# A change to a kernel

A Trainium2 kernel in raw Bass. Each change is traced through the code before it is run; then its result is given, and at the end why.

## The inputs

From the reference program:

~~~python
D_MODEL = 1024
BATCH = 1
SEQ = 512
DEPTH = 1
HEAD_DIM = 64
NSA_HEADS = 8
NSA_KV_HEADS = 2
NSA_REP = NSA_HEADS // NSA_KV_HEADS
CMP_LEN = 32
CMP_STRIDE = 16
CMP_HIDDEN = 256
SLC_LEN = 64
SLC_COUNT = 16
WINDOW = 512
DSA_HEADS = 8
KV_LATENT = 128
IDX_HEADS = 8
IDX_DIM = 64
IDX_TOPK_MAX = 256
N_HEADS_TOTAL = NSA_HEADS + DSA_HEADS
MIX_WIDTH = N_HEADS_TOTAL * HEAD_DIM
N_BUCKETS = 32
BUCKET_EXACT = 16
BUCKET_MAX_DIST = 128
N_EXPERTS = 32
TOP_K = 4
D_EXPERT = D_MODEL
SWIGLU_LIMIT = 7.0
SWIGLU_ALPHA = 1.702
MOE_BLOCK = 128
Q_BLOCK = 128
SLC_Q_BLOCK = 32
FORCE_SCORE = 1e4
LN_EPS = 1e-5
RMS_EPS = 1e-6
DEEPNORM_ALPHA = (2 * DEPTH) ** 0.25
DEEPNORM_BETA = (8 * DEPTH) ** -0.25
IN_COLS = sum(IN_SPLITS)
kernel_name = 'hybrid_nsa_dsa_moe_deepnorm_block'
~~~

The reference program's inputs, by name, type and shape:

~~~text
x: float32 [1, 512, 1024]
c: float32 [1, 1024]
w_ada: float32 [1, 1024, 6144]
b_ada: float32 [1, 6144]
w_in: float32 [1, 1024, 2528]
cmp_k_pos: float32 [1, 32, 64]
cmp_k_w1: float32 [1, 2048, 256]
cmp_k_w2: float32 [1, 256, 64]
cmp_v_pos: float32 [1, 32, 64]
cmp_v_w1: float32 [1, 2048, 256]
cmp_v_w2: float32 [1, 256, 64]
ckv_gain: float32 [1, 128]
kidx_gain: float32 [1, 64]
kidx_bias: float32 [1, 64]
w_uk: float32 [1, 8, 128, 64]
w_uv: float32 [1, 8, 128, 64]
nsa_out_gain: float32 [1, 512]
dsa_out_gain: float32 [1, 512]
rel_bias: float32 [32, 16]
w_out: float32 [1, 1024, 1024]
ln1_gain: float32 [1, 1024]
ln1_bias: float32 [1, 1024]
w_router: float32 [1, 1024, 32]
b_router: float32 [1, 32]
w_gate: float32 [1, 32, 1024, 1024]
b_gate: float32 [1, 32, 1024]
w_up: float32 [1, 32, 1024, 1024]
b_up: float32 [1, 32, 1024]
w_down: float32 [1, 32, 1024, 1024]
b_down: float32 [1, 32, 1024]
ln2_gain: float32 [1, 1024]
ln2_bias: float32 [1, 1024]
~~~

## The kernel

This version passes the check below. Parts that the changes do not touch are left out, as marked.

~~~python
import math
from contextlib import ExitStack
import concourse.bass as bass
import numpy as np
from concourse import mybir
T = 512
D = 1024
P = 128
QT = T // P
KC = D // P
DH = 64
NH = 8
# ... lines 13 to 39 left out
GT = 32
NX = 128
NXL = NX + 4
# ... lines 43 to 45 left out
FIRST_A, FIRST_B = 0, 1
# ... lines 47 to 49 left out
def build_layer(nc, a, out):
    f32, bf16, i32, u32 = mybir.dt.float32, mybir.dt.bfloat16, mybir.dt.int32, mybir.dt.uint32
    ALU, ACT, AX = mybir.AluOpType, mybir.ActivationFunctionType, mybir.AxisListType
    ds = bass.ds
    ctx = ExitStack()
    with ctx:
        def sb(name, shape, dt=f32):
            return ctx.enter_context(nc.sbuf_tensor(name, shape, dt))
        def sem(name):
            return ctx.enter_context(nc.semaphore(name))
        arena = sb("arena", [P, 48, D])
        ring = arena[:, 0:24, :]
        att = arena[:, 24:40, :].rearrange("p a b -> p (a b)")
        hT = arena[:, 40:44, :].rearrange("p a (c t) -> p (a c) t", t=T)
        pa = arena[:, 44:48, :].rearrange("p a b -> p (a b)")
        ringf = ring[:, :, :].rearrange("p a b -> p (a b)")
        hTf = hT[:, :, :].rearrange("p a b -> p (a b)")
        w_in = ringf[:, 0:KC * IN_COLS].rearrange("p (k n) -> p k n", k=KC)
        ada1 = att[:, :].rearrange("p (k n) -> p k n", k=KC)
        def part(first, *shape):
# ... lines 70 to 72 left out
            v = att[:, first:first + n]
# ... lines 74 to 121 left out
        wis = small[:, 204:236].rearrange("p (q n) -> p q n", q=QT)
        st = small[:, 236:260].rearrange("p (q n) -> p q n", q=QT)
        mv = small[:, 260:268].rearrange("p (q n) -> p q n", q=QT)
        ss4, rs4, rk4 = small[:, 268:272], small[:, 272:276], small[:, 276:280]
        usum, umin = small[:, 280:376], small[:, 376:472]
        rsum = small[:, 472:568]
        max8 = small[:, 568:576]
        cnt, need = small[:, 576:577], small[:, 577:578]
        kin = work.rearrange("p (q n) -> p q n", q=QT)
        w2 = ringf[:, 20224:20480].rearrange("p (s f d) -> p s f d", s=2, f=2)
        wukv = ringf[:, 20480:21504].rearrange("p (s h d) -> p s h d", s=2, h=NH)
        sel_s = ringf[:, 21504:23040].rearrange("p (q t) -> p q t", q=3)
        E_sb = ringf[0:16, 21504:21504 + EW]
        selm = ringf[:, 23040:23808].bitcast(bf16).rearrange("p (q t) -> p q t", q=3)
        ada_bias = ringf[:, 20480:21504].rearrange("p (u n) -> p u n", u=4)
        rst, msq, rtmp = small[:, 580:584], small[:, 584:588], small[:, 588:592]
        ones = ringf[:, 24096:24224]
        cone = ringf[:, 24320:24576].bitcast(bf16)
        banks = ctx.enter_context(nc.psum_tensor("banks", [P, 8, 512], f32))
        bank = [banks[:, n, :] for n in range(8)]
        YB = [(bank[m], bank[n]) for m, n in ((7, 0), (1, 2), (3, 4), (1, 2))]
        XB = [(bank[m], bank[n]) for m, n in ((4, 5), (6, 7), (2, 3), (4, 5))]
        e_d = nc.dram_tensor("bias_by_distance", (16, EW), f32).ap()
        w_out = ringf[:, 8192:16384].rearrange("p (k n) -> p k n", k=KC)
        ada_ring = [ringf[:, n * 4096:(n + 1) * 4096].rearrange("p (k n) -> p k n", k=KC) for n in range(4)]
# ... lines 147 to 153 stand in the diff
        h2T = [v.rearrange("p (k t) -> p k t", k=KC) for v in (ringf[:, 20480:21504], hTf[:, 0:1024], hTf[:, 1024:2048], ringf[:, 20480:21504])]
        ada_part = ringf[:, 22016:22784].rearrange("p (u n) -> p u n", u=3)
        w_rt = ringf[:, 23808:24064].rearrange("p (k e) -> p k e", k=KC)
        b_rt = ringf[:, 24064:24096]
        ms = master[:, :, :].rearrange("p a b -> p (a b)")
        cb = cbias[:, :, :].rearrange("p a b -> p (a b)")
        TG = cb[:, 0:198].bitcast(bf16).rearrange("p (q e n) -> p q e n", q=QT, n=3)
        posr = cb[:, 200:332].rearrange("p (q n) -> p q n", q=QT)
        moe_cst = cb[:, 332:365]
        iota4 = moe_cst[:, M_IOTA:M_IOTA + GT].unsqueeze(1).to_broadcast([P, 4, GT])
        TGk = cb[:, 365:377].bitcast(bf16).rearrange("p (q n) -> p q n", q=QT)
        ends_i = cb[:, 445:448].bitcast(i32)
        slot_tok, backv, warm = cb[:, 409:410], cb[:, 410:411], cb[:, 411:412]
        land_i, item_i = ([ms[:, 400 * v + c:400 * v + c + w].bitcast(i32) for v in range(2)] for c, w in ((0, NX + 2), (136, NXL)))
        perm_i, done_i, done7_i, base_i = ([ms[:, 400 * v + c:400 * v + c + NE].bitcast(i32) for v in range(2)] for c in (272, 304, 336, 368))
        G2 = cst[:, 256:512]
        lnst = misc[:, 768:816].rearrange("p (q n) -> p q n", q=QT)
        lnmv = misc[:, 816:824].rearrange("p (q n) -> p q n", q=QT)
        lnr = misc[:, 824:832].rearrange("p (n q) -> p n q", q=QT)
        val = misc[:, 832:840].rearrange("p (n v) -> p n v", v=2)
        held = misc[:, 840:846].rearrange("p (n v) -> p n v", v=2)
        idx_g, idx_s = misc[:, 846:847].bitcast(u32), misc[:, 847:848].bitcast(u32)
        lg, sel, eq4, cum4, ex4 = (ringf[:, 21504 + 128 * n:21632 + 128 * n].rearrange("p (q e) -> p q e", q=QT) for n in range(5))
        fresh = ringf[:, 23568:23696].rearrange("p (q e) -> p q e", q=QT)
        selb = ringf[:, 22144:22208].bitcast(bf16).rearrange("p (q e) -> p q e", q=QT)
        m8 = ringf[:, 22208:22240].rearrange("p (q n) -> p q n", q=QT)
        rsm = ringf[:, 22240:22272].rearrange("p (n q) -> p n q", q=QT)
        tc = ringf[0:NE, 22272:22272 + M_W - M_TIE]
        tie, thr = tc[:, 0:33], tc[:, M_THR - M_TIE:M_THR - M_TIE + 16]
        kth, parity = tc[:, M_K - M_TIE:M_K - M_TIE + NX], tc[:, M_PAR - M_TIE:M_PAR - M_TIE + NX]
        ecol = tc[:, M_E - M_TIE:M_E - M_TIE + 1]
        steps = ringf[0:NE, 22592:23120].rearrange("p (e k) -> p e k", k=16)
        n33, key = ringf[0:NE, 23120:23153], ringf[0:NE, 23160:23193]
        tA, tB, tC = (ringf[0:NE, 23200 + 32 * n:23232 + 32 * n] for n in range(3))
        ccol = [ringf[0:NE, 23296 + n:23297 + n] for n in range(24)]
        other_row, curve = (ringf[0:NE, 22592 + 64 * n:22624 + 64 * n] for n in range(2))
        gap_row, chosen_row, square_row, rises = (cst[0:NE, 512 + NE * n:544 + NE * n] for n in range(4))
        nearest, taken = misc[0:NE, 800:801], misc[0:NE, 801:802]
        second2, rest2, size2, place2, before2, start2, ending2, order2, start1, moved = (misc[0:NE, 802 + n:803 + n] for n in range(10))
        kth7, parity7 = (banks[0:NE, 7, 128 * n:128 * n + 128] for n in range(2))
        iota7 = banks[:, 7, 352:480]
        place7, part7, ident7 = (banks[0:NE, 7, 256 + NE * n:288 + NE * n] for n in range(3))
        size_row = cb[0:NE, 413:445]
        starts2 = misc[0:NE, 768:800]
        items2 = identb[0:NE, :]
        loads2, diag2 = (cb[0:NE, 377 + 16 * n:393 + 16 * n].bitcast(bf16) for n in range(2))
        cols2, one2 = cb[0:NE, 198:200].bitcast(bf16), cb[0:NE, 412:413].bitcast(bf16)
        trib = identb
        gcl = cst[:, 0:256]
        sig, ucl = (bank[n][:, 0:256] for n in (5, 6))
        yb, xg = (misc[:, 256 * n:256 * n + 256] for n in range(2))
        hTe = misc[:, 512:768].rearrange("p (k t) -> p k t", k=KC)
# ... lines 206 to 213 stand in the diff
        ft = ringf[:, 4096:8192].rearrange("p (q n) -> p q n", q=QT)
        ada_d = nc.dram_tensor("conditioning", (3, D), f32).ap()
        h2_d = nc.dram_tensor("moe_input", (4 * T, D // 4), f32).ap()
        acc_d = nc.dram_tensor("moe_output", (4 * T, D // 4), f32).ap()
        h2_rows = h2_d.rearrange("(t j) n -> t (j n)", j=4)
        acc_rows = acc_d.rearrange("(t j) n -> t (j n)", j=4)
        bias_d = nc.dram_tensor("expert_bias", (4 * NE, 768), f32).ap()
        bias_rows_d = bias_d.rearrange("(e j) n -> e j n", j=4)
        loads = {}
        def loaded(name):
            if name not in loads:
                loads[name] = sem("ld_" + name)
            return loads[name]
        chain_s = {k: sem("own_" + k) for k in ("dve", "act", "pool")}
        s_bias = sem("bias_table_ready")
        s_bias_sb = sem("bias_table_in_sbuf")
        s_silu = sem("silu_ready")
        s_xT = sem("xT_ready")
        s_ada = sem("ada_ready")
        s_adaT = sem("ada_columns_ready")
        s_hT = sem("hT_ready")
        s_proj = sem("proj_done")
        s_pev = [sem("proj_evac_dve"), sem("proj_evac_act")]
        s_nat = sem("norms_ready")
        s_sqrt = sem("sqrt_done")
# ... lines 239 to 253 left out
        s_relu = sem("relu_ready")
        s_isc = sem("index_score_used")
        s_S = sem("logits_done")
        s_ttr = sem("biased_ready")
        s_exp = sem("exp_ready")
        s_nrm = sem("probs_ready")
        s_T = sem("probs_transposed")
        s_Tev = sem("probsT_in_sbuf")
        s_PV = sem("pv_done")
        s_O, s_oev, s_sq = sem("pair_done"), sem("pair_in_sbuf"), sem("squares_ready")
        s_ss, s_rt, s_mix = sem("squares_summed"), sem("inverse_roots_ready"), sem("mix_ready")
        s_rb = sem("inverse_roots_spread")
        s_sel = sem("selection_ready")
        s_gT, s_gTev = sem("gelu_transposed"), sem("geluT_in_sbuf")
        s_cS, s_cSub, s_cExp, s_cN = sem("cmp_logits"), sem("cmp_shifted"), sem("cmp_exp"), sem("cmp_probs")
        s_cT, s_cTev = sem("cmp_T"), sem("cmp_T_in_sbuf")
        s_hTa, s_gsig, s_tab, s_idb = sem("hT_ready_act"), sem("gates_ready"), sem("table_row_ready"), sem("square_bf16_ready")
        s_quart, s_qev = sem("ada_quarters_done"), sem("ada_quarters_in_sbuf")
        s_y, s_yrd = sem("w_out_done"), sem("y_used")
        s_lv, s_lr, s_xh, s_h2, s_h2st = sem("ln_var"), sem("ln_root"), sem("xhat_ready"), sem("h2_ready"), [sem(f"h2_stored{n}") for n in range(2)]
        s_ab, s_x1 = sem("ln_rows_ready"), sem("x1_ready")
        s_rT, s_rTev, s_rl, s_rex, s_rnm = sem("h2_transposed"), sem("h2T_in_sbuf"), sem("router_logits"), sem("router_exp"), sem("router_max")
        s_selb, s_pos, s_tables = sem("selected_ready"), sem("positions_done"), sem("tables_ready")
        s_rows2, s_pos2 = sem("table_rows_ready"), sem("table_products_done")
        s_below = sem("rows_below_down_units_free")
# ... lines 279 to 285 stand in the diff
        s_gu, s_dn = sem("gate_up_slot_used"), sem("down_slot_used")
        s_oh, s_rtm, s_idx = sem("one_hot_ready"), sem("slots_done"), sem("slot_indices_ready")
        s_val, s_ws, s_ix = sem("slot_values_in_turn"), sem("slot_values_moved_on"), sem("scatter_indices_ready")
        s_g, s_sc = sem("gathered"), sem("scattered")
        s_xe = sem("rows_transposed")
        s_a, s_gdr, s_sig, s_urd = sem("gate_up_done"), sem("gate_read"), sem("sigmoid_ready"), sem("up_read")
        s_pr, s_act = sem("gated_ready"), sem("activations_ready")
        s_at, s_c, s_yb = sem("activations_transposed"), sem("down_done"), sem("y_weighted")
        s_al = [sem(f"moe_output{q}_loaded") for q in range(QT)]
        s_fo, s_out = sem("final_ready"), sem("stored")
        s_past, s_dpast = sem("pool_past_waits"), sem("dve_past_waits")
        proj = [(False, q, nat[:, q, :]) for q in range(QT)]
        proj += [(True, QI + P * j, qiT[:, j, :]) for j in range(4)]
        proj += [(True, KCC, kcT), (True, VCC, vcT), (True, KSC, ksT), (True, KWC, kwT)]
        proj += [(True, QN + P * j, qnT[:, j, :]) for j in range(4)]
        proj += [(True, QD + P * j, qdT[:, j, :]) for j in range(4)]
        NPJ = len(proj)
        def w_in_part(col):
            return 0 if col >= NAT else 1 if col >= QI else 4 if col >= QD else 2 if col >= KCC else 3
        def last_step(p):
            return 8 * p + 7 if p < 4 else 4 * p + 19
        def bias_rows(p):
            return (p, p + 4) if p < 4 else (2 * p, 2 * p + 1)
        def half_of(h):
            return slice(h * DH, (h + 1) * DH)
        def index_bank(n):
            return 4 if n % 2 == (n >= 8) else 6
        def pj_scale(i):
            return -0.125 if (i >= 12) else None
        def pj_wait(eng, i):
            if i < 8:
                eng.wait_ge(s_pev[i % 2], i // 2 + 1)
            else:
                eng.wait_ge(s_pev[1], i - 3)
        blocks = ExitStack()
        block = blocks.enter_context(nc.Block())
        @block.sync
        def _(sp):
# ... lines 324 to 330 stand in the diff
                load(f"ada{n // 2}", ada_half[n], a["w_ada"][0, :, c0:c0 + 512].rearrange("(k p) n -> p k n", p=P))
            load("cst", cst[:, :], a["k_cst"])
            load("tab", onehot, a["k_onehot"])
            load("tab", tab[0:N_BUCKETS, :], a["rel_bias"])
            with nc.allow_non_contiguous_dma(reason="small vectors with features on partitions"):
                load("bada", cT, a["c"].rearrange("b (k p) -> p (b k)", p=P))
                load("bada", badaT, a["b_ada"][:, 0:2 * D].rearrange("b (k p) -> p (b k)", p=P))
            load("x0", xn[:, 0, :], a["x"][0, 0:P, :])
            for part2 in range(4):
                load(f"ada{part2}", ada1[:, 2 * part2:2 * part2 + 2, :],
                     a["w_ada"][0, part2 * 256:(part2 + 1) * 256, 0:2 * D].rearrange("(k p) n -> p k n", p=P))
            for n, (src, dst, w) in enumerate(W_IN_MOVES):
                if n == 4:
                    load("x", xn[:, 1:QT, :], a["x"][0, P:T, :].rearrange("(q p) n -> p q n", p=P))
                load(f"w_in{w_in_part(dst)}", w_in[:, :, dst:dst + w],
                     a["w_in"][0, :, src:src + w].rearrange("(k p) n -> p k n", p=P))
            with nc.allow_non_contiguous_dma(reason="small vectors with features on partitions"):
                for s, n in enumerate(("cmp_k_pos", "cmp_v_pos")):
                    load("small", pos2[:, s, :], a[n][0].rearrange("(l p2) d -> (p2 d) l", p2=2))
                load("small", ckvg, a["ckv_gain"].rearrange("a p -> p a"))
                for half in range(2):
                    hs = slice(half * DH, (half + 1) * DH)
                    load("small", kig[hs], a["kidx_gain"].rearrange("a p -> p a"))
                    load("small", kib[hs], a["kidx_bias"].rearrange("a p -> p a"))
                for g in range(NG):
# ... lines 356 to 379 left out
            for s, src in enumerate((kcT, vcT)):
                for g in range(NG):
                    for lp in range(2):
                        sp.dma_start(X[lp * DH:(lp + 1) * DH, s, g, 0:T - 1],
                                     src[g * DH:(g + 1) * DH, lp:T - 1 + lp]).then_inc(s_X, 16)
            sp.wait_ge(s_proj, 12)
            for m in range(2):
                load("w1", w1[1][:, :, m, :], a["cmp_v_w1"][0].rearrange("(k m p) f -> p m k f", m=2, p=P)[:, m])
            sp.wait_ge(s_proj, NPJ)
            sp.wait_ge(s_cmp, 1)
            for n in range(4):
                ada_load(n)
            for n, c in enumerate((2, 4, 3, 5)):
                for j in range(4):
                    c0 = c * D + 256 * j
                    load("ada_bias", ada_bias[32 * j:32 * j + 32, n, :], a["b_ada"][:, c0:c0 + 256].to_broadcast([32, 256]))
            sp.wait_ge(s_sel, 3)
            load("w_rt", w_rt, a["w_router"][0].rearrange("(k p) n -> p k n", p=P))
            load("w_rt", b_rt, a["b_router"].to_broadcast([P, NE]))
            masters_after(0)
            sp.wait_ge(s_quart, 2)
            ada_load(4)
            ada_load(5)
            masters_after(1)
            sp.wait_ge(s_quart, 3)
            ada_load(6)
            ada_load(7)
# ... lines 407 to 418 stand in the diff
                sp.dma_start(arena[:, rows2, :], src).then_inc(s_wd[q] if ready is None else ready, 16)
            def bias_load(sem_, c0, c1, e, b):
                dst = brow[1:P:GT, b, c0:c1]
                if type(b) is not int:
                    dst = dst.rearrange("p a n -> p (a n)")
# ... lines 424 to 432 stand in the diff
            load("w_out", w_out[:, 4:8, :], a["w_out"][0, 512:1024, :].rearrange("(k p) n -> p k n", p=P))
            masters_after(3)
            sp.wait_ge(s_qev, 4)
            load("ada_d", ada_d.rearrange("u (j n) -> j u n", j=4), ada_part[0:P:32, :, :])
            sp.wait_ge(s_O, 4)
            for n, name in enumerate(("b_gate", "b_up", "b_down")):
                load("b_exp", bias_d[:, 256 * n:256 * n + 256], a[name][0].rearrange("e (j n) -> (e j) n", j=4))
            sp.wait_ge(loaded("ada_d"), 16)
            for n in range(3):
                row_load(n, ada_d[n:n + 1, :])
            row_load(3, a["ln1_gain"])
            row_load(4, a["ln1_bias"])
            masters_after(4)
            masters_after(5)
            sp.wait_ge(s_T, NS)
            load("x", x1, a["x"].rearrange("b (q p) n -> p (b q) n", p=P))
# ... lines 449 to 461 stand in the diff
                sp.wait_ge(s_x1, q + 1)
                sp.dma_start(acc_rows[q * P:(q + 1) * P, :], x1[:, q, :]).then_inc(s_zst, 16)
            rows_out(0)
            rows_out(1)
            rows_out(2)
            sp.wait_ge(s_idb, 2)
            load("cst", moe_cst, a["k_moe"][:, 0:M_TIE])
# ... lines 469 to 483 stand in the diff
            bias_load(s_bd, 512, 768, eB, 1)
            for n in range(2):
                sp.wait_ge(s_h2st[n], 32)
            sp.wait_ge(s_rT, QT)
            for q in (0, 1):
                down_load(q, eA, 0)
            for q in (0, 1):
                down_load(q, eB, 24, s_wdb)
            sp.wait_ge(s_zst, 16 * QT)
            for q in (2, 3):
                down_load(q, eB, 24, s_wdb)
            sp.wait_ge(s_below, 1)
            for q in (2, 3):
                down_load(q, eA, 0)
            sp.wait_ge(s_wdb, 64)
            for q in range(4):
                sp.wait_ge(s_wd[q], 16)
                sp.sem_inc(s_wd[q], 16)
            sp.wait_ge(s_tables, 1)
            n_items = sp.value_load(ends_i[0:1, 0:1], min_val=NE, max_val=NX)
# ... lines 504 to 523 stand in the diff
                for q in range(4):
                    if q == 3:
                        sp.wait_ge(s_c, done + 1)
                    elif q:
                        sp.wait_ge(s_dn, done * 3 + q)
                    sp.wait_ge(s_wd[q], x * 16)
                    down_load(q, e, first)
            with sp.Fori(2, CHOSEN_FIRST + 2) as x:
                reload(x, 0)
            sp.wait_ge(s_tables, 2)
            with sp.Fori(CHOSEN_FIRST + 2, NE) as x:
                reload(x, 1)
            sp.wait_ge(s_gu, n_items * 7)
            row_load(5, a["ln2_gain"])
            row_load(6, a["ln2_bias"])
            sp.wait_ge(s_sc, n_items * 16 + 32)
            for q in range(QT):
                sp.dma_start(acc[:, q, :], acc_rows[q * P:(q + 1) * P, :]).then_inc(s_al[q], 16)
            for q in range(QT):
                sp.wait_ge(s_fo, q + 1)
                sp.dma_start(out[0, q * P:(q + 1) * P, :], ft[:, q, :]).then_inc(s_out, 16)
            sp.wait_ge(s_out, 16 * QT)
        @block.gpsimd
        def _(pool):
            pool.wait_ge(loaded("cst"), 16)
# ... lines 549 to 564 left out
            def link(ins):
                own[0] += 1
                ins.then_inc(chain_s["pool"], 1)
                pool.wait_ge(chain_s["pool"], own[0])
            def squares(p):
                pool.wait_ge(s_oev, p + 1)
                n, first = p // 4, p % 4 == 0
                own_sq = sqs[n] if first else sq[:, 2 * n + 1, :]
                if first:
# ... lines 574 to 587 left out
            pool.wait_ge(loaded("rows"), 80)
# ... lines 589 to 606 left out
            def gather(ready, free):
                pool.wait_ge(s_idx, ready)
                if free is not None:
# ... lines 610 to 618 left out
            def scatter(moved, weighted, landed):
                pool.wait_ge(s_ix, moved)
                pool.wait_ge(s_yb, weighted)
                pool.wait_ge(s_sc, landed)
# ... lines 623 to 637 left out
            n_items = pool.value_load(ends_i[0:1, 0:1], min_val=NE, max_val=NX)
# ... lines 639 to 646 left out
        def _(pe):
# ... lines 648 to 658 left out
            def x_transposes(q):
                for k in range(KC):
# ... lines 661 to 665 left out
            for k in range(KC):
                if k % 2 == 0:
                    pe.wait_ge(loaded(f"ada{k // 2}"), 16)
                for c in range(4):
                    last = nc.tensor.matmul(bank[7][32 * c:32 * c + 32, :], siluc[:, k:k + 1].to_broadcast([P, 32]),
                                            ada1[:, k, c * 512:(c + 1) * 512], start=(k == 0), stop=(k == KC - 1))
# ... lines 672 to 745 left out
            for i, (tr, where, _dst) in enumerate(proj):
# ... lines 747 to 762 left out
                for k in range(KC):
                    if not tr:
                        last = nc.tensor.matmul(b[:, 0:NATW], hT[:, k, where * P:(where + 1) * P],
                                                w_in[:, k, NAT:NAT + NATW], start=(k == 0), stop=(k == KC - 1))
                        continue
                    last = nc.tensor.matmul(b[:, :], w_in[:, k, where:where + P], hT[:, k, :], start=(k == 0), stop=(k == KC - 1))
# ... lines 769 to 779 left out
            def quarters_part(i, m):
# ... lines 781 to 783 left out
                for k in (2 * m, 2 * m + 1):
                    for j in range(4):
                        last = nc.tensor.matmul(bank[7][32 * j:32 * j + 32, 0:256], siluc[:, k:k + 1].to_broadcast([P, 32]),
                                                ada_half[2 * i + j // 2][:, k, (j % 2) * 256:(j % 2 + 1) * 256],
                                                start=(k == 0), stop=(k == KC - 1))
# ... lines 789 to 810 left out
            def mixed(q, n, k0, k1):
                for k in range(k0, k1):
                    pe.wait_ge(s_mix, k + 1 if k >= 4 else 4)
                    last = nc.tensor.matmul(YB[q][n][:, :], mixT[:, k, q * P:(q + 1) * P], w_out[:, k, n * 512:(n + 1) * 512],
                                            start=(k == 0), stop=(k == KC - 1))
                if k1 == KC:
# ... lines 817 to 836 left out
            def logits(s):
# ... lines 838 to 840 left out
                if s == 32 and masked is False:
# ... lines 842 to 864 left out
            def outputs(s):
# ... lines 866 to 882 left out
                if p < 4 and s == last_step(p):
                    pe.wait_ge(s_cTev, 2)
                    rows32 = slice(CP * p, CP * p + CP)
# ... lines 886 to 905 left out
            for n in range(2):
                mixed(0, n, 4, KC)
            mixed(1, 1, 0, 4)
            for n in range(2):
                mixed(1, n, 4, KC)
            def router_transposes(q):
# ... lines 912 to 915 left out
                for k in range(KC):
                    last = nc.tensor.transpose(bank[b + k // 4][:, (k % 4) * P:(k % 4 + 1) * P], h2[:, q % 2, k * P:(k + 1) * P], ident)
                last.then_inc(s_rT, 1)
            def router_logits(q):
                pe.wait_ge(s_rTev, 2 * q + 2)
                for k in range(KC):
                    last = nc.tensor.matmul(bank[7 if q < 3 else 0][:, q * NE:(q + 1) * NE], h2T[q][:, k, :], w_rt[:, k, :], start=(k == 0), stop=(k == KC - 1))
                last.then_inc(s_rl, 1)
            for n in range(2):
                mixed(2, n, 0, KC)
            pe.wait_ge(s_yrd, 2)
            mixed(3, 0, 0, KC)
# ... lines 928 to 930 left out
            mixed(3, 1, 0, KC)
# ... lines 932 to 945 left out
                                     start=(q2 == 0), stop=(q2 == q))
            for q in range(QT):
                nc.tensor.matmul(bank[6][0:NE, 0:NE], cone[:, 0:NE], selb[:, q, :], start=(q == 0), stop=(q == QT - 1))
            for q in range(QT):
                last = nc.tensor.matmul(bank[6][0:NE, NE:NE + 1], selb[:, q, :], cone[:, 0:1], start=(q == 0), stop=(q == QT - 1))
            last.then_inc(s_pos, 1)
            for n in range(4):
                last = nc.tensor.matmul(bank[n][:, :], cone[:, 0:P], cone[:, :], start=True, stop=True)
            last.then_inc(s_open, 1)
            def slots():
                for q in range(QT):
                    last = nc.tensor.matmul(bank[4][:, 0:6], OH[:, q, :], TGk[:, q, :], start=(q == 0), stop=(q == QT - 1))
                last.then_inc(s_rtm, 1)
            pe.wait_ge(s_selb, 3)
            for q in range(QT):
                last = nc.tensor.matmul(bank[4][:, 0:3], OH[:, q, :], TGk[:, q, 0:3], start=(q == 0), stop=(q == QT - 1))
            last.then_inc(s_pos, 1)
            pe.wait_ge(s_oh, 1)
            for q in range(QT):
                last = nc.tensor.matmul(bank[4][:, 3:6], OH[:, q, :], TGk[:, q, 3:6], start=(q == 0), stop=(q == QT - 1))
            last.then_inc(s_rtm, 1)
            def strip(j):
                return slice(GT * j, GT * j + GT)
            def quarter(j):
                return slice(256 * j, 256 * j + 256)
# ... lines 971 to 980 stand in the diff
                pe.wait_ge(s_wd[q], landed)
                for c in range(2):
                    for j in range(4):
                        last = nc.tensor.matmul(bank[2 * b + 1][strip(j), 0:256], actT[:, q, c, :], DN(b, q, c)[:, quarter(j)],
                                                start=False, stop=(q == 3 and c == 1), skip_group_check=True)
                last.then_inc(s_c if q == 3 else s_dn, 1)
            def down_begins(b, landed, ready):
                pe.wait_ge(s_at, ready)
                pe.wait_ge(s_db, ready)
                for q in (0, 1):
                    down(b, q, landed)
            pe.sem_inc(s_gu, 6)
            pe.sem_inc(s_dn, 2)
            pe.wait_ge(s_oh, 2)
            pe.wait_ge(s_idx, 1)
            slots()
            pe.wait_ge(loaded("cst"), 48)
            pe.wait_ge(s_gb, 1)
            pe.wait_ge(s_xe, 1)
            for k in range(KC):
                gate_up(0, k, 64 if k >= 4 else 32)
            def land(m, v):
                return pe.value_load(land_i[v][0:1, ds(m, 1)], min_val=0, max_val=NE - 1)
            def table_products(v):
                pe.wait_ge(s_rows2, v + 1)
# ... lines 1006 to 1015 left out
            def gate_up_begins(b, m, at):
                pe.wait_ge(s_gb, m + 1)
                pe.wait_ge(s_xe, m + 1)
                for k in range(6):
                    gate_up(b, k, at * 32 + 32)
            def second_half(b, m, at, at1):
                down_begins(1 - b, at1 * 16 + 16, m)
                for k in (6, 7):
                    gate_up(b, k, at * 32 + 32)
# ... lines 1025 to 1040 left out
            n_items = pe.value_load(ends_i[0:1, 0:1], min_val=NE, max_val=NX)
            n_pairs = pe.value_load(ends_i[0:1, 1:2], min_val=NE // 2, max_val=NX // 2)
# ... lines 1043 to 1069 left out
        def _(act):
# ... lines 1071 to 1075 left out
            for q in range(QT):
                act.wait_ge(s_xT, q + 1)
                for k in range(4, KC):
                    nc.scalar.activation(hT[:, k, q * P:(q + 1) * P], XB[q][1][:, (k - 4) * P:(k - 3) * P], ACT.Identity, bias=adaT[:, k:k + 1],
                                         scale=adaT[:, 8 + k:9 + k]).then_inc(s_hTa, 1)
            def projected(i):
                act.wait_ge(s_proj, i + 1)
                dst = proj[i][2]
                src = bank[i % 4][:, 0:dst.shape[-1]]
                sc = pj_scale(i)
                nc.scalar.activation(dst, src, ACT.Copy, scale=1.0 if sc is None else sc).then_inc(s_pev[1], 1)
# ... lines 1087 to 1195 left out
            n_items = act.value_load(ends_i[0:1, 0:1], min_val=NE, max_val=NX)
# ... lines 1197 to 1201 left out
            def link(ins):
                own[0] += 1
                ins.then_inc(chain_s["act"], 1)
                act.wait_ge(chain_s["act"], own[0])
# ... lines 1206 to 1218 left out
        def _(dve):
            own = [0]
            def link(ins):
                own[0] += 1
                ins.then_inc(chain_s["dve"], 1)
                dve.wait_ge(chain_s["dve"], own[0])
# ... lines 1225 to 1249 left out
            for i in range(0, 8, 2):
                dve.wait_ge(s_proj, i + 1)
                dst = proj[i][2]
                src = bank[i % 4][:, 0:dst.shape[-1]]
                nc.vector.tensor_copy(dst, src).then_inc(s_pev[0], 1)
# ... lines 1255 to 1400 left out
            def scaled(n, first, end):
                dve.wait_ge(s_rb, n + 1)
                for k in range(4 * n + first, 4 * n + end):
# ... lines 1404 to 1437 left out
            def statistics(src, q):
                for half in range(2):
                    last = nc.vector.bn_stats(lnst[:, q, half * 6:(half + 1) * 6], src[:, half * 512:(half + 1) * 512])
# ... lines 1441 to 1443 left out
            def choices():
                dve.wait_ge(s_rl, 3)
                qs, n = slice(0, 3), 3
# ... lines 1447 to 1475 left out
            dve.wait_ge(loaded("rows"), 80)
            for q in range(QT):
# ... lines 1478 to 1490 left out
                for half in range(2):
                    hs = slice(half * 512, (half + 1) * 512)
# ... lines 1493 to 1510 left out
            def rows_transposed(landed):
                dve.wait_ge(s_g, landed)
                nc.vector.transpose(hTe, xg.rearrange("p (t k) -> p k t", k=KC)).then_inc(s_xe, 1)
# ... lines 1514 to 1540 left out
            def scatter_indices(moved, landed):
                dve.wait_ge(s_ws, moved)
                dve.wait_ge(s_sc, landed)
# ... lines 1544 to 1548 left out
            def gate_up_bias(b, landed, read):
                dve.wait_ge(s_bg, landed)
# ... lines 1551 to 1553 left out
            def down_bias(b, landed, read):
                dve.wait_ge(s_bd, landed)
# ... lines 1556 to 1558 left out
            def load_of(m, v):
                return dve.value_load(land_i[v][0:1, ds(m, 1)], min_val=0, max_val=NE - 1) * 16 + 16
            def expert_of(m, v):
                return ds(dve.value_load(item_i[v][0:1, ds(m, 1)], min_val=0, max_val=NE), 1)
# ... lines 1563 to 1583 left out
            first = slice(FIRST_A, FIRST_A + 1)
            one_hot_rows(first).then_inc(s_selb, 1)
# ... lines 1586 to 1598 left out
            one_hot_weights(first)
# ... lines 1600 to 1605 left out
            one_hot(slice(FIRST_B, FIRST_B + 1))
            moved_on(1, 1, 2, 2)
            gate_up_bias(1, 32, 0)
            (rank, cum, total, inA1, sumA, gap, fill, inA, turn, second, place, nA, rest, nB, pairs, kcol, ends_at, passed) = ccol[0:18]
            n_row, key_row, key_col, n_col = n33[:, 0:NE], key[:, 0:NE], key[:, NE:NE + 1], n33[:, NE:NE + 1]
            def total_where(mask, dst):
                link(nc.vector.tensor_tensor_reduce(out=tC, in0=mask, in1=n_row, scale=1.0, scalar=0.0,
                                                    op0=ALU.mult, op1=ALU.add, accum_out=dst))
            def row_of(col, dst):
                link(nc.vector.transpose(dst, col.to_broadcast([NE, NE])))
# ... lines 1616 to 1618 left out
            def body_front(b, m, here, landed, bias_landed):
# ... lines 1620 to 1625 left out
                if type(m) is not int or m != 2:
# ... lines 1627 to 1635 left out
            def body_back(m, landed, v=1):
                if type(m) is int and m == 2:
# ... lines 1638 to 1640 left out
                if type(m) is int and m == 9:
                    tables_kept(1)
                if type(m) is int and m == 0:
                    one_hot(slice(FIRST_B, FIRST_B + 1))
                elif type(m) is not int or m > 1:
                    one_hot(expert_of(m + 3, v))
                scatter_indices(m + 3, landed)
            def switching_curve():
                nc.vector.tensor_scalar(kcol, ecol, NE + 1.0, None, ALU.add)
                link(nc.vector.scalar_tensor_tensor(ends_at, cum, RATE, rank, ALU.mult, ALU.subtract))
                link(nc.vector.scalar_tensor_tensor(ends_at, second, 1e3, ends_at, ALU.mult, ALU.add))
                link(nc.vector.tensor_scalar(ends_at, ends_at, LEAD - RATE / 2 - AFTER, None, ALU.add))
                row_of(ends_at, curve)
# ... lines 1654 to 1656 left out
                row_of(passed, curve)
# ... lines 1658 to 1678 left out
            def table_rows():
                order_so_far()
                link(nc.vector.tensor_scalar(part7, square_row, place2, None, ALU.is_lt))
                link(nc.vector.tensor_tensor_reduce(out=part7, in0=part7, in1=size_row, scale=1.0, scalar=0.0,
                                                    op0=ALU.mult, op1=ALU.add, accum_out=before2))
                link(nc.vector.scalar_tensor_tensor(start2, before2, 2.0, rest2, ALU.mult, ALU.add))
                nc.vector.tensor_tensor(moved, start2, start1, ALU.subtract)
                link(nc.vector.transpose(starts2, start2.to_broadcast([NE, NE])))
                link(nc.vector.scalar_tensor_tensor(ending2, size2, 2.0, start2, ALU.mult, ALU.add))
                nc.vector.tensor_scalar(items2, kth7, start2, None, ALU.is_ge)
                link(nc.vector.tensor_scalar(part7, starts2, start2, 0.0, ALU.is_lt, ALU.add, accum_out=order2))
                nc.vector.tensor_scalar(diag2, ident7, moved, None, ALU.mult)
                nc.vector.tensor_scalar(loads2, kth7[:, 0:NE], order2, None, ALU.is_equal)
                link(nc.vector.scalar_tensor_tensor(items2, kth7, ending2, items2, ALU.is_lt, ALU.mult))
                nc.vector.tensor_copy(cols2[:, 1:2], order2)
                nc.vector.tensor_scalar(cols2[:, 2:3], start2, -1.0, None, ALU.add)
                nc.vector.tensor_copy(start1, start2)
                nc.vector.scalar_tensor_tensor(items2, parity7, second2, items2, ALU.is_equal, ALU.mult).then_inc(s_rows2, 1)
            def tables_kept(v):
                dve.wait_ge(s_pos2, v + 1)
                starts, items, lands = bank[4][:, 32:64], bank[4][0:1, 64:64 + NX], bank[4][0:1, 192:192 + NX]
                experts, before_it, streams = (bank[4][0:1, 320 + NE * n:352 + NE * n] for n in range(3))
                nc.vector.memset(item_i[v][0:1, NX:NXL], NE)
                nc.vector.memset(land_i[v][0:1, NX:NX + 2], 0)
                nc.vector.tensor_scalar(item_i[v][0:1, 0:NX], items, float(NE), None, ALU.add)
# ... lines 1704 to 1710 stand in the diff
                dve.wait_ge(s_tables, v + 1)
            link(nc.vector.tensor_tensor(steps, bank[6][0:NE, 0:NE + 1].unsqueeze(2).to_broadcast([NE, NE + 1, 16]),
                                         thr.unsqueeze(1).to_broadcast([NE, NE + 1, 16]), ALU.is_gt))
            link(nc.vector.tensor_reduce(n33, steps, AX.X, ALU.add))
            link(nc.vector.tensor_tensor(n33, n33, key, ALU.max))
            rows_transposed(16)
            slot_values(2, 3)
            one_hot(first)
            nc.vector.tensor_reduce(total, n_row, AX.X, ALU.add)
            link(nc.vector.scalar_tensor_tensor(key, n33, float(NE), tie, ALU.mult, ALU.add))
            nc.vector.tensor_scalar(tB, key_row, key_col, 0.0, ALU.is_gt, ALU.add, accum_out=rank)
            link(nc.vector.tensor_scalar(tA, key_row, key_col, None, ALU.is_ge))
            total_where(tA, cum)
            link(nc.vector.tensor_scalar(inA1, cum, 2.0, total, ALU.mult, ALU.is_le))
            row_of(inA1, tA)
            total_where(tA, sumA)
            link(nc.vector.scalar_tensor_tensor(gap, total, 0.5, sumA, ALU.mult, ALU.subtract))
            link(nc.vector.tensor_scalar(fill, rank, gap, float(NE - 1), ALU.add, ALU.is_ge))
            link(nc.vector.scalar_tensor_tensor(fill, rank, NE - 1.5, fill, ALU.is_lt, ALU.mult))
            link(nc.vector.tensor_tensor(inA, inA1, fill, ALU.max))
            nc.vector.tensor_scalar(turn, rank, -2.0, 128.0, ALU.mult, ALU.add)
            link(nc.vector.tensor_scalar(second, inA, -1.0, 1.0, ALU.mult, ALU.add))
            link(nc.vector.scalar_tensor_tensor(place, turn, second, rank, ALU.mult, ALU.add))
            row_of(place, tA)
            nc.vector.tensor_copy(place7, tA)
            nc.vector.tensor_copy(size_row, n_row)
            nc.vector.tensor_copy(size2, n_col)
            nc.vector.tensor_copy(second2, second)
            nc.vector.tensor_copy(cols2[:, 0:1], ecol)
            nc.vector.tensor_copy(cols2[:, 3:4], second)
# ... lines 1741 to 1746 left out
            nc.vector.tensor_tensor(rest2, rest, second, ALU.mult)
# ... lines 1748 to 1778 left out
            n_items = dve.value_load(ends_i[0:1, 0:1], min_val=NE, max_val=NX)
            n_pairs = dve.value_load(ends_i[0:1, 1:2], min_val=NE // 2, max_val=NX // 2)
# ... lines 1781 to 1787 left out
            dve.wait_ge(loaded("rows"), 112)
            for q in range(QT):
# ... lines 1790 to 1795 left out
                link(nc.vector.scalar_tensor_tensor(t, acc[:, q, :], lnmv[:, q, 0:1], ln2g, ALU.add if q else ALU.subtract, ALU.mult))
                nc.vector.scalar_tensor_tensor(t, t, lnr[:, 1, q:q + 1], ln2b, ALU.mult, ALU.add).then_inc(s_fo, 1)
        blocks.close()
def constants():
# ... lines 1800 to 1825 left out
    moe[:, M_K:M_K + NX] = np.arange(NX)
    moe[:, M_PAR:M_PAR + NX] = np.arange(NX) % 2
# ... lines 1828 to 1842 left out
~~~

## The check

Each version is built for the chip and then run in the instruction-level simulator with its race detector on. The run must end, and the outputs must be finite and agree with the reference within bounds. A version can fail by a data race, a semaphore race, a deadlock, NaN or inf, wrong values, a read of memory that it has not written, or a refusal by the build. The simulator fills memory that was never written with NaN and refuses most reads of bytes that still belong to an earlier tile.

## Change 1, to the kernel above

~~~diff
--- before.py
+++ after.py
@@ -147,7 +147,7 @@
         ada_half = ada_ring + ada_ring
         rows = [att[:, n * D:(n + 1) * D] for n in (0, 1, 2, 3, 6)]
         g1r, sc2r, sh2r, ln1g, ln1b = rows[0:5]
-        ln2g, ln2b = arena[:, 24, :], arena[:, 25, :]
+        ln2g, ln2b = arena[:, 24, :], arena[:, 26, :]
         x1 = xn
         yt = ringf[:, 16384:18432].rearrange("p (u n) -> p u n", u=2)
         h2 = ringf[:, 18432:20480].rearrange("p (u n) -> p u n", u=2)
@@ -206,8 +206,6 @@
         brow = ms[:, 0:1536].rearrange("p (b n) -> p b n", b=2)
         actT = ms[:, 1536:1792].rearrange("p (q c t) -> p q c t", q=4, c=2)
         OH = ms[:, 1792:2048].bitcast(bf16).rearrange("p (q n) -> p q n", q=QT)
-        def GU(b, k, m):
-            return arena[:, 24 * b + 2 * k + m, :]
         def DN(b, q, c):
             return arena[:, 24 * b + 16 + 2 * q + c, :]
         acc = ringf[:, 0:4096].rearrange("p (q n) -> p q n", q=QT)
@@ -279,7 +277,7 @@
         s_zero, s_zst = sem("zero_ready"), sem("moe_output_begun")
         s_gb, s_db = sem("gate_up_bias_in_bank"), sem("down_bias_in_bank")
         s_free, s_open = sem("ring_part_free"), sem("expert_banks_open")
-        s_wg = [sem(f"gate_up{k}_loaded") for k in range(KC)]
+        s_wg = [sem(f"gate_up_pair{i}_loaded") for i in range(KC // 2)]
         s_wd = [sem(f"down{q}_loaded") for q in range(4)]
         s_wdb = sem("second_down_loaded")
         s_bg, s_bd = sem("gate_up_bias_loaded"), sem("down_bias_loaded")
@@ -324,7 +322,7 @@
             def load(name, dst, src):
                 sp.dma_start(dst, src).then_inc(loaded(name), 16)
             def row_load(n, src):
-                dst = rows[n] if n < 5 else arena[:, 19 + n, :]
+                dst = rows[n] if n < 5 else (ln2g, ln2b)[n - 5]
                 load("rows", dst, src.to_broadcast([P, D]))
             def ada_load(n):
                 c0 = (2, 2, 4, 4, 3, 3, 5, 5)[n] * D + (n % 2) * 512
@@ -407,12 +405,10 @@
             masters_after(2)
             def row_of(first, n):
                 return first + n if type(first) is int else ds(first + n, 1)
-            def gate_up_load(k, e, first, m):
-                dst = arena[:, row_of(first, 2 * k + m), :]
-                if type(first) is not int:
-                    dst = dst.rearrange("p a n -> p (a n)")
-                src = a["w_up" if m else "w_gate"][0, e].rearrange("a (p k) n -> k p (a n)", k=KC)[k]
-                sp.dma_start(dst, src).then_inc(s_wg[k], 16)
+            def gate_up_load(i, e, first, m):
+                rows2 = slice(first + 4 * i + 2 * m, first + 4 * i + 2 * m + 2) if type(first) is int else ds(first + (4 * i + 2 * m), 2)
+                src = a["w_up" if m else "w_gate"][0, e].rearrange("a (p i k) n -> i p (a k) n", i=KC // 2, k=2)[i]
+                sp.dma_start(arena[:, rows2, :], src).then_inc(s_wg[i], 16)
             def down_load(q, e, first, ready=None):
                 rows2 = slice(first + 16 + 2 * q, first + 18 + 2 * q) if type(first) is int else ds(first + (16 + 2 * q), 2)
                 src = a["w_down"][0, e].rearrange("a (p q c) n -> q p (a c) n", q=4, c=2)[q]
@@ -424,9 +420,9 @@
                 sp.dma_start(dst, bias_rows_d[e, :, c0:c1].rearrange("a j n -> (a j) n")).then_inc(sem_, 16)
             eA, eB = slice(FIRST_A, FIRST_A + 1), slice(FIRST_B, FIRST_B + 1)
             sp.wait_ge(s_quart, 4)
-            for k in range(4):
+            for i in range(2):
                 for m in range(2):
-                    gate_up_load(k, eA, 0, m)
+                    gate_up_load(i, eA, 0, m)
             sp.wait_ge(s_quart, 5)
             for g in range(NG):
                 load("w_out", w_out[half_of(g), 0:4, :], a["w_out"][0, 256 * g:256 * g + 256, :].rearrange("(j d) n -> d j n", d=DH))
@@ -449,13 +445,13 @@
             sp.wait_ge(s_PV, NS)
             sp.wait_ge(s_ss, 2)
             sp.wait_ge(loaded("b_exp"), 48)
-            def second(k):
-                if k < 4:
-                    sp.wait_ge(s_wg[k], 32)
+            def second(i):
+                if i < 2:
+                    sp.wait_ge(s_wg[i], 32)
                 for m in range(2):
-                    gate_up_load(k, eB, 24, m)
-            for k in (2, 4, 5, 6, 7):
-                second(k)
+                    gate_up_load(i, eB, 24, m)
+            for i in (2, 3):
+                second(i)
             def rows_out(q):
                 sp.wait_ge(s_h2, q + 1)
                 sp.dma_start(h2_rows[q * P:(q + 1) * P, :], h2[:, q % 2, :]).then_inc(s_h2st[q % 2], 16)
@@ -469,15 +465,15 @@
             load("cst", tc, a["k_moe"][0:NE, M_TIE:M_W])
             sp.wait_ge(s_mix, 8)
             sp.wait_ge(s_free, 1)
-            for k in range(4, KC):
-                sp.wait_ge(s_wg[k], 32)
+            for i in range(2, KC // 2):
+                sp.wait_ge(s_wg[i], 32)
                 for m in range(2):
-                    gate_up_load(k, eA, 0, m)
+                    gate_up_load(i, eA, 0, m)
             bias_load(s_bg, 0, 512, eA, 0)
             bias_load(s_bd, 512, 768, eA, 0)
             rows_out(3)
-            for k in (0, 1, 3):
-                second(k)
+            for i in range(2):
+                second(i)
             sp.wait_ge(s_bg, 16)
             sp.wait_ge(s_bd, 16)
             bias_load(s_bg, 0, 512, eB, 1)
@@ -504,20 +500,20 @@
             def reload(x, v):
                 e = ds(sp.value_load(perm_i[v][0:1, ds(x, 1)], min_val=0, max_val=NE - 1), 1)
                 done = sp.value_load(done_i[v][0:1, ds(x, 1)], min_val=1, max_val=NX)
-                done7 = sp.value_load(done7_i[v][0:1, ds(x, 1)], min_val=7, max_val=7 * NX)
+                done7 = sp.value_load(done7_i[v][0:1, ds(x, 1)], min_val=8, max_val=7 * NX + 1)
                 b = sp.value_load(base_i[v][0:1, ds(x, 1)], min_val=0, max_val=1)
                 first = b * 24
                 sp.wait_ge(s_bg, x * 16)
                 sp.wait_ge(s_gu, done7)
                 bias_load(s_bg, 0, 512, e, ds(b, 1))
-                for k in range(KC):
-                    if k == KC - 1:
+                for i in range(KC // 2):
+                    if i == KC // 2 - 1:
                         sp.wait_ge(s_a, done)
-                    elif k:
-                        sp.wait_ge(s_gu, done7 + k)
-                    sp.wait_ge(s_wg[k], x * 32)
+                    elif i:
+                        sp.wait_ge(s_gu, done7 + 2 * i)
+                    sp.wait_ge(s_wg[i], x * 32)
                     for m in range(2):
-                        gate_up_load(k, e, first, m)
+                        gate_up_load(i, e, first, m)
                 sp.wait_ge(s_dn, done * 3)
                 sp.wait_ge(s_bd, x * 16)
                 bias_load(s_bd, 512, 768, e, ds(b, 1))
@@ -971,10 +967,12 @@
             def two(v):
                 return v.rearrange("p (m n) -> p m n", m=2)
             def gate_up(b, k, landed):
-                pe.wait_ge(s_wg[k], landed)
+                if k % 2 == 0:
+                    pe.wait_ge(s_wg[k // 2], landed)
+                pair = arena[:, 24 * b + 4 * (k // 2):24 * b + 4 * (k // 2) + 4, :].rearrange("p (m r) n -> p m r n", m=2)
                 for j in range(4):
                     last = nc.tensor.matmul(two(bank[2 * b][strip(j), :]), hTe[:, k, :],
-                                            arena[:, 24 * b + 2 * k:24 * b + 2 * k + 2, quarter(j)],
+                                            pair[:, :, k % 2, quarter(j)],
                                             start=False, stop=(k == KC - 1), skip_group_check=True)
                 last.then_inc(s_a if k == KC - 1 else s_gu, 1)
             def down(b, q, landed):
@@ -1704,7 +1702,8 @@
                 nc.vector.tensor_scalar(perm_i[v][0:1, :], experts, float(NE), None, ALU.add)
                 nc.vector.tensor_copy(land_i[v][0:1, 0:NX], lands)
                 nc.vector.tensor_scalar(done_i[v][0:1, :], before_it, 0.0, None, ALU.max)
-                nc.vector.tensor_scalar(done7_i[v][0:1, :], before_it, 0.0, 7.0, ALU.max, ALU.mult)
+                link(nc.vector.tensor_scalar(done7_i[v][0:1, :], before_it, 0.0, 7.0, ALU.max, ALU.mult))
+                nc.vector.tensor_scalar(done7_i[v][0:1, :], done7_i[v][0:1, :], 1.0, None, ALU.add)
                 nc.vector.tensor_copy(base_i[v][0:1, :], streams)
                 nc.vector.scalar_tensor_tensor(posr[:, :, 0:NE], starts.unsqueeze(1).to_broadcast([P, QT, NE]), 16.0, posr[:, :, 0:NE],
                                                ALU.mult, ALU.add).then_inc(s_tables, 1)
~~~

### Trace

1. The diff, in order.
 - `ln2b`: arena row 25 becomes 26.
 - `GU` is removed.
 - `s_wg`: eight semaphores become four, one per pair.
 - `row_load`: n = 5, 6 now takes `(ln2g, ln2b)[n - 5]`.
 - `gate_up_load`: one DMA moves two k rows of gate or up.
 - First loads of eA: k 0..3 become i 0..1.
 - `second`: k (2,4,5,6,7) becomes i (2,3), and later k (0,1,3) becomes i (0,1).
 - Late eA loads: k 4..7 become i 2..3.
 - `reload`: new `done7` bounds, and `s_gu`, `s_a`, `s_wg` waits per pair.
 - PE `gate_up`: waits at even k, with a strided moving operand.
 - `tables_kept`: `done7_i` gains 1 through a linked op and an in-place add.

2. Layout. With first = 24b, `gate_up_load(i, e, first, m)` writes rows 24b+4i+2m and the next. For i = 0, gate k=0,1 lie in rows 0,1 and up k=0,1 in rows 2,3. For i = 3, gate lies in 12,13 and up in 14,15. `DN` starts at row 16, so there is no overlap. PE takes rows 24b+4(k//2) through +3 as (m r) and picks r = k%2. For k=5, b=1 the rows are 32..35 and the pick is 33 and 35, which are gate k=5 and up k=5. The output view is [32, 2, 256] and the operand is [128, 2, 256]. Dim 0 is still the partition dim, and the later step of 2*D elements stays in the arena's row.

3. Source rows. The old rearrange gives feature row 8p+k. The new `(p i k)` with i=4, k=2 gives 8p+2i+k', the same feature for k = 2i+k'. The shape is [128, 2, 1024], the same as the destination. With a register expert, e is still a `ds(..., 1)` slice, so a = 1 and `(a k)` is a plain stride. `down_load` is built the same way with a `ds(..., 2)` destination, so the operand form is legal.

4. Does the startup load land on live rows? eA i = 0,1 writes rows 0..7, as k 0..3 did. `second` for i = 2,3 writes 32..39, as k 4..7 did. The conditioning rows are `rows[n]` at arena 24, 25, 26, 27 and 30. The early load of k=2 into 28,29 is dropped rather than widened to 28..31, which would have hit row 30. Rows 24..31 are all loaded after `s_mix` 8, `s_free` and `rows_out(3)`, where k 0, 1, 3 were already loaded over 24..27, 30 and 31. Late eA writes 8..15, as before. No row is written ahead of a wait for its readers that guarded it before.

5. Semaphore values at startup. Pair 0: A brings 32, then B waits 32 and brings 64. Pair 2: B brings 32, then A waits 32 and brings 64. PE's first item uses `64 if k >= 4 else 32`: k=0 and 2 wait 32 on pairs 0 and 1 (A landed), and k=4 and 6 wait 64 on pairs 2 and 3. The second item waits 64 throughout by `at * 32 + 32` with at = 1. Reload x=2 waits 64, x=31 waits 992. Each wait counts the full sum of the DMAs issued on that semaphore up to the load it needs, and SP waits for that sum before it issues the next load of the pair, so no partial completion from a later DMA can satisfy it.

6. Odd k on PE has no wait. Printed callers run 0..7, 0..5 and (6, 7), each starting on an even k with one `landed` for both members; the even wait covers both rows and PE executes in program order. Calls in the unprinted PE lines cannot be inspected.

7. Does `reload` overwrite a row still being read? `pe.sem_inc(s_gu, 6)` plus seven increments per item gives 6+7(d-1)+k+1 = 7d+k after k of item d. Pair i needs k = 2i+1, so 7d+2i+1. The table now holds 7d+1, so i=0 waits 7d+1 (k=1), i=1 waits 7d+3 (k=3), i=2 waits 7d+5 (k=5). For i=3, `s_a >= done` is k=7 of item d. With d=1 the values are 8, 10, 12; with d=50 they are 351, 353, 355; the bounds 8 and 7*128+1 = 897 hold. Matmuls complete in order, as the Trainium skill's TensorE page states, so each count covers all four strips of both k.

8. The bias load also uses `done7`. It formerly waited for k=0 of item d and now waits for k=1. k=0 already requires the bias in its bank through `s_gb`, so the later threshold is at least as strong. Can it close a cycle? k=1 needs only pair 0 of item d, issued with k=0 long before; likewise k=3 needs pair 1. PE progress through item d depends on earlier reloads only, so nothing waits on the reload being held.

9. The table op. `link(...)` writes 7*max(before,0), increments the DVE chain and waits for it, then the in-place `+1.0` reads the result. Without that wait the same-engine read would be unsafe by the VectorE page of the Trainium skill; the link supplies it. Values up to 897 are exact in fp32 and int32 output conversion is already used here. The add precedes the op that increments `s_tables`, with `base_i` between. `tables_kept(1)` sits at the Python integer m == 9, so `own` counts one increment per execution. Unused x<2 entries may hold 1, but the loops start at 2.

10. Final norm rows. `s_gu >= n_items*7` means k=0 of the last item is done. If that item is in stream 1, k=0 used rows 24 (gate) and 26 (up), while row 25 is gate k=1 and may still be read. Row 25 would now race; `ln2b` at row 26 avoids exactly that. Writer `row_load(6)` and reader `ln2b` share the alias, behind "rows" 112 = 80+32. `acc` and `ft` occupy rows 0..7.

11. Leftovers. Any unprinted use of `GU` or of `s_wg[k]` by k would matter, but every printed use is converted; printed `gate_up` never called `GU`.

12. No fault follows from the printed lines. The riskiest new access is the reload of pair i over rows of two k steps, closed by `done7 + 2 * i` with the table's added 1; the next is `ln2b`, closed by its move to row 26. The forecast is a pass.

Verdict before the run: it passes the check (chance of passing: 90 in 100).

### Result

The version passed the check. It also gave the right result on a Trainium2 chip.

## Why change 1 passed

A near version failed with a data race:

~~~text
RaceCondition: Single-core race (core 0)
WRITE(arena) without proper synchronization with prior op READ(arena) which is PE instruction #6792, but this WRITE is only synchronized with PE instructions through #6791. The current op is SDMA packets on HWDGE queue of SP (qSPDynamicHW) engines 0,1,2,3,4,5,6,7,8,9,10,11,12,13,14,15 (#568 on engine 0).
Prior Instruction I-3686 :  PE Matmult out=[dt.float32@banks_set+1024:[[4096, 32], [1, 512]]] in=[dt.float32@arena_set+25600:[[49152, 128], [2048, 2], [1, 256]], dt.float32@misc_set+544:[[848, 128], [1, 32]]] start_tensor_calc=False stop_tensor_calc=False tile_size=(128, 32) tile_position=(0, 0) 
[cut]
~~~

From that version to this one:

~~~diff
--- before.py
+++ after.py
@@ -148,5 +148,5 @@
         rows = [att[:, n * D:(n + 1) * D] for n in (0, 1, 2, 3, 6)]
         g1r, sc2r, sh2r, ln1g, ln1b = rows[0:5]
-        ln2g, ln2b = arena[:, 24, :], arena[:, 25, :]
+        ln2g, ln2b = arena[:, 24, :], arena[:, 26, :]
         x1 = xn
         yt = ringf[:, 16384:18432].rearrange("p (u n) -> p u n", u=2)
@@ -323,5 +323,5 @@
                 sp.dma_start(dst, src).then_inc(loaded(name), 16)
             def row_load(n, src):
-                dst = rows[n] if n < 5 else arena[:, 19 + n, :]
+                dst = rows[n] if n < 5 else (ln2g, ln2b)[n - 5]
                 load("rows", dst, src.to_broadcast([P, D]))
             def ada_load(n):
~~~

The riskiest place is the load of the final norm rows. `sp.wait_ge(s_gu, n_items * 7)` passes once k = 0 of the last item is done: 6 + 7(n_items - 1) + 1 = 7 * n_items. In the old layout, rows 24 and 25 were gate and up of k = 0 in stream 1, so that wait covered both. The paired layout puts gate k = 0, 1 in rows 24, 25 and up k = 0, 1 in rows 26, 27, so the wait now covers rows 24 and 26. `ln2g, ln2b = arena[:, 24, :], arena[:, 26, :]`, together with `(ln2g, ln2b)[n - 5]`, writes exactly those rows.

The near version still wrote row 25. Its message names the matmul reading `arena_set+25600`, which is row 25 (25 * 1024), with a step of 2048 to row 27, and output at `banks_set+1024`, which is bank 2. That is the first strip of k = 1 in stream 1. The write was ordered only through #6791, while #6792 reads the row.

The deciding rule comes from the code and the message: a wait covers only the matmuls up to the counted one. The reloads keep it too: the table's added 1 and `done7 + 2 * i` give 7d+1, 7d+3 and 7d+5, the odd k of pairs 0, 1 and 2. `s_a` covers pair 3.

The trace in hindsight. The forecast was right. Step 10 decided it: it found that k = 0 frees rows 24 and 26 while row 25 may still be read, the pair the near version's message shows. Steps 5 and 7 close the other real risks, and their values recount: 64 and 992; 8, 10, 12; 351, 353, 355; and 897. Step 6 left unprinted `gate_up` calls open, and step 11 left unprinted uses of `GU` or `s_wg` open; the pass shows that none breaks the run. Step 9 relied on the existing int32 conversion, which the correct result on the chip supports.

To carry over. When a change reorders which operands share neighbouring buffer rows, recompute for every later writer of those rows which matmul its semaphore count covers, including one-off loads after the loop that reuse the rows for other data.
